# A change to a kernel

A Trainium2 kernel in Tile for eight cores. Each change is traced through the code before it is run; then its result is given, and at the end why.

## The inputs

From the reference program:

~~~python
D_MODEL = 1024
BATCH = 1
SEQ = 1024
DEPTH = 4
N_MIXERS = 3
BLOCK_Q = 128
EPS = 1e-6
GLA_HEADS = 4
GLA_KEY_DIM = D_MODEL // 2
GLA_VAL_DIM = D_MODEL
GLA_DK = GLA_KEY_DIM // GLA_HEADS
GLA_DV = GLA_VAL_DIM // GLA_HEADS
GLA_GATE_RANK = 16
GLA_GATE_NORMALIZER = 16.0
GLA_CHUNK = 64
GLA_IN = 2 * GLA_KEY_DIM + 2 * GLA_VAL_DIM + GLA_GATE_RANK
MLA_HEADS = 16
MLA_Q_RANK = 256
MLA_KV_RANK = 128
MLA_NOPE = 128
MLA_ROPE = 64
MLA_V = 128
MLA_WIDTH = MLA_HEADS * MLA_V
MLA_IN = MLA_Q_RANK + MLA_KV_RANK + MLA_ROPE + MLA_WIDTH
ROPE_THETA = 10000.0
SB_HEADS = 16
SB_HEAD_DIM = 64
SB_WIDTH = SB_HEADS * SB_HEAD_DIM
SB_IN = 4 * SB_WIDTH
N_GLA_LAYERS = (DEPTH + 2) // 3
N_MLA_LAYERS = (DEPTH + 1) // 3
N_SB_LAYERS = DEPTH // 3
kernel_name = "interleaved_gla_mla_stickbreaking_trunk"
_drawn_inputs = setup_float32
def setup_float32(seed: int = 0) -> dict:
    key = jax.random.key(0)
    ks = jax.random.split(key, 20)
    def w(k, shape, fan_in):
        return jax.random.normal(k, shape, jnp.float32) * (fan_in ** -0.5)
    def gain(k, shape):
        return 1.0 + 0.01 * jax.random.normal(k, shape, jnp.float32)
    nA, nB, nC = N_GLA_LAYERS, N_MLA_LAYERS, N_SB_LAYERS
    return {
        "x": jax.random.normal(ks[0], (BATCH, SEQ, D_MODEL), jnp.float32),
        "norm_g": gain(ks[1], (DEPTH, D_MODEL)),
        "final_g": gain(ks[2], (D_MODEL,)),
        "gla_w_in": w(ks[3], (nA, D_MODEL, GLA_IN), D_MODEL),
        "gla_w_gate2": w(ks[4], (nA, GLA_GATE_RANK, GLA_KEY_DIM), GLA_GATE_RANK),
        "gla_b_gate": 0.1 * jax.random.normal(ks[5], (nA, GLA_KEY_DIM), jnp.float32),
        "gla_norm_g": gain(ks[6], (nA, GLA_DV)),
        "gla_w_out": w(ks[7], (nA, GLA_VAL_DIM, D_MODEL), GLA_VAL_DIM),
        "mla_w_in": w(ks[8], (nB, D_MODEL, MLA_IN), D_MODEL),
        "mla_q_norm_g": gain(ks[9], (nB, MLA_Q_RANK)),
        "mla_kv_norm_g": gain(ks[10], (nB, MLA_KV_RANK)),
        "mla_w_uq": w(ks[11], (nB, MLA_Q_RANK, MLA_HEADS * (MLA_NOPE + MLA_ROPE)), MLA_Q_RANK),
        "mla_w_ukv": w(ks[12], (nB, MLA_KV_RANK, MLA_HEADS * (MLA_NOPE + MLA_V)), MLA_KV_RANK),
        "mla_w_out": w(ks[13], (nB, MLA_WIDTH, D_MODEL), MLA_WIDTH),
        "sb_w_in": w(ks[14], (nC, D_MODEL, SB_IN), D_MODEL),
        "sb_w_out": w(ks[15], (nC, SB_WIDTH, D_MODEL), SB_WIDTH),
    }
def setup_float32(seed=0):
    import zlib
    import numpy as np
    out = dict(_drawn_inputs(seed))
    spreads = {}
    factors = {'norm_g': 2.99,
     'final_g': 5.568,
     'gla_norm_g': 6.571,
     'mla_q_norm_g': 8.0,
     'mla_kv_norm_g': 8.0}
    for name, (base, spread) in spreads.items():
        noise = np.random.default_rng([zlib.crc32(name.encode()), seed]).standard_normal(out[name].shape)
        drawn = base * np.exp(spread * noise) if base else spread * noise
        out[name] = __import__('jax').numpy.asarray(drawn.astype(out[name].dtype))
    for name, factor in factors.items():
        out[name] = (out[name] * factor).astype(out[name].dtype)
    return out
def setup_inputs():
    return {k: jnp.asarray(v).astype(jnp.bfloat16) for k, v in setup_float32(0).items()}
~~~

## The kernel

This version passes the check below. Parts that the changes do not touch are left out, as marked.

~~~python
import contextlib
import numpy as np
import ml_dtypes
import concourse.bass as bass
from concourse import mybir
from concourse.libnrt import PhysicalAddress, get_dma_mask_from_physical
from concourse.replica_groups import logical_to_physical_core_id
DT = mybir.dt.bfloat16
H = mybir.dt.float16
F32 = mybir.dt.float32
AF = mybir.ActivationFunctionType
ALU = mybir.AluOpType
AX = mybir.AxisListType
G8 = [list(range(8))]
MESH = ("core_a", "core_b", "hbm")
# ... lines 16 to 53 stand in the diff
    return {
        "x": (None, MESH, None),
        "mla_w_uq": (None, None, MESH),
        "mla_w_ukv": (None, None, MESH),
    }
def _bf(a):
    return np.ascontiguousarray(a).astype(ml_dtypes.bfloat16)
def _consts():
    i = np.arange(128)
    s, t = i[:, None], i[None, :]
    ident = np.eye(128)
# ... lines 65 to 72 left out
    sb_neg = np.where(t <= s, NEG, 0.0)
    ntri = np.where(s >= t, -1.0, 0.0)
    nones = -np.ones((128, 128))
    mend = -(s > t).astype(np.float64) / 16.0
    packed = np.concatenate([ident, 0.5 * ident, m1, cm, mla_neg, sb_neg, ntri, nones, mend, m2], axis=1)
# ... lines 78 to 84 left out
    tab_t = 192.0 ** -0.5 * np.concatenate([np.tile(c64.T, (2, 1)), np.tile(s64.T, (2, 1))], axis=1)
    id16 = np.concatenate([ident, 0.5 * ident, 512.0 * ident, 8.0 * ident], axis=1)
    return _bf(packed), tab_tok.astype(np.float16), tab_t.astype(np.float16), id16.astype(np.float16)
class K:
    pass
# ... lines 90 to 99 left out
def _build(tc, nc, ins, out, wp, ap, kp):
# ... lines 101 to 106 left out
    cur = K()
    @contextlib.contextmanager
    def banks(n1, n2, ns=0):
        with tc.psum_pool(name="ps", bufs=1, reuse_waits="tile") as pp:
            cur.pp, cur.n1, cur.n2, cur.ns = pp, n1, n2, ns
            yield
    def b1(shape, dt=F32):
        return cur.pp.tile(shape, dt, name="b1", tag="b1", bufs=cur.n1)
    def bs(shape, dt=F32):
        return cur.pp.tile(shape, dt, name="bs", tag="bs", bufs=cur.ns)
    def b2(shape, dt=F32):
        return cur.pp.tile(shape, dt, name="b2", tag="b2", bufs=cur.n2)
# ... lines 119 to 122 left out
    def preload(func):
        nc.scalar.activation(dumo[:], dummy[:], func)
    preload(AF.Softplus)
# ... lines 126 to 129 left out
    ident, _, m1, cm, mla_neg, sb_neg, ntri, nones, mend = (cst[:, 128 * i:128 * i + 128] for i in range(9))
    m2 = cst[:, 1152:1160]
    ident16, hident, xident, oident = (cst16[:, 128 * i:128 * i + 128] for i in range(4))
# ... lines 133 to 163 left out
    def s2(i, shape, dt=DT):
        return kp.tile(shape, dt, name=f"s2_{i}", tag=f"s2_{i}", bufs=1)
# ... lines 166 to 169 left out
    def load_gla(j, w):
        win = ins["gla_w_in"][j].rearrange("(k p) n -> p k n", p=128)
        w.a = wp.tile([128, 8, 16], DT, name="gla_a", tag="gla_a")
        small = nc.sync
        small.dma_start(out=w.a[:], in_=win[:, :, 3072:3088])
        w.g2 = wp.tile([17, 512], DT, name="gla_g2", tag="gla_g2")
        small.dma_start(out=w.g2[0:16], in_=ins["gla_w_gate2"][j])
        small.dma_start(out=w.g2[16:17], in_=ins["gla_b_gate"][j:j + 1, :])
        w.gn = wp.tile([128, 256], DT, name="gla_gn", tag="gla_gn")
        w.part = [None] * 4
        for i, lo, n in ((1, 512, 512), (2, 1024, 1024), (0, 0, 512), (3, 2048, 1024)):
            t = wp.tile([128, 8, n], DT, name=f"gla_w{i}", tag=f"gla_w{i}")
            st = 1024 // n
            for k in range(0, 8, st):
                wload(out=t[:, k:k + st], in_=win[:, k:k + st, lo:lo + n])
            w.part[i] = t
            if i == 2 and j == 0:
                wload(out=cst[:, 0:1024], in_=d_pack[:, 0:1024])
            if i == 3:
                nc.sync.dma_start(out=w.gn[:], in_=ins["gla_norm_g"][j:j + 1, :].to_broadcast([128, 256]))
# ... lines 190 to 242 left out
    def load_sb_qkv(w):
# ... lines 244 to 252 left out
        for i in range(2):
            w.v.append(wp.tile([128, 8, 512], DT, name=f"sb_v{i}", tag=f"gla_w{i}"))
# ... lines 255 to 264 left out
    wg0 = K()
    load_gla(0, wg0)
# ... lines 267 to 270 left out
    ws = K()
# ... lines 272 to 274 left out
    def rstd_of(ssq, n, width, eps=EPS):
        ms = kp.tile([128, n], F32, name="ms", tag="ms", bufs=4)
        nc.vector.tensor_scalar(ms[:], ssq, 1.0 / width, eps, op0=ALU.mult, op1=ALU.add)
# ... lines 278 to 280 left out
    def warm(n):
        p = b1([128, 512])
        for i in range(n):
            nc.tensor.matmul(p[:], ident16, cst16[:], start=i == 0, stop=i == n - 1)
    class Norm:
        def __init__(self, gb, slot=None):
            self.gb = gb
            self.ssq = kp.tile([128, 3], F32, name="ssq", tag="ssq")
            self.xg = kp.tile([128, 1024], H, name="xg", tag="xg", bufs=1)
            self.junk = kp.tile([128, 512], DT, name="junk", tag="junk", bufs=1)
            self.part = kp.tile([128, 1], F32, name="part", tag="part")
            if slot is not None:
                self.raw = s2(slot, [128, 8, 128], H)
        def piece(self, i, add, gain=None):
            o, n = SPL[i]
            sl = slice(o, o + n)
            if gain is None:
                gain = self.gb[:, sl]
            if add is not None:
                nc.vector.tensor_tensor(out=x[:, sl], in0=x[:, sl], in1=add, op=ALU.add)
# ... lines 301 to 303 left out
            nc.scalar.activation(self.junk[:, 0:n], src, AF.Square, scale=1.0 / 512, accum_out=self.ssq[:, i:i + 1])
            nc.vector.scalar_tensor_tensor(out=self.xg[:, sl], in0=src, scalar=0.0625, in1=gain,
                                           op0=ALU.mult, op1=ALU.mult)
            if i == 2:
                nc.vector.scalar_tensor_tensor(out=self.part[:], in0=self.ssq[:, 0:1], scalar=EPS / 256,
                                               in1=self.ssq[:, 1:2], op0=ALU.add, op1=ALU.add)
        def tr(self, i):
            o, n = SPL[i]
            c, m = o // 128, n // 128
            pt = b1([128, m, 128], H)
            for k in range(m):
                nc.tensor.transpose(pt[:, k], self.xg[:, 128 * (c + k):128 * (c + k) + 128], ident16)
            if i == 0:
                nc.scalar.copy(self.raw[:, c:c + m], pt[:])
            else:
                nc.vector.tensor_copy(self.raw[:, c:c + m], pt[:])
        def pieces(self, adds, gains=(None,) * 3):
            self.piece(0, adds[0], gains[0])
            self.piece(1, adds[1], gains[1])
            if self.raw is not None:
                self.tr(0)
            self.piece(2, adds[2], gains[2])
            if self.raw is not None:
# ... lines 327 to 329 left out
        def rstd(self):
            self.ms = kp.tile([128, 1], F32, name="ms", tag="ms", bufs=4)
            nc.vector.tensor_tensor(out=self.ms[:], in0=self.ssq[:, 2:3], in1=self.part[:], op=ALU.add)
            self.r = kp.tile([128, 1], F32, name="nrstd", tag="nrstd")
            nc.gpsimd.tensor_tensor(out=self.r[:], in0=self.ms[:], in1=nhalf[:, 0:1], op=ALU.pow)
        def last(self):
            self.tr(2)
            self.dg = kp.tile([128, 128], H, name="ndg", tag="dg", bufs=4)
            nc.vector.tensor_scalar(self.dg[:], ident16, self.r[:], None, op0=ALU.mult)
        def rows(self):
            p = b1([128, 128])
# ... lines 341 to 350 stand in the diff
    def transpose_to(dst, src, n):
        for c in range(0, n, 4):
            m = min(4, n - c)
            pt = b1([128, m, 128], H)
            for i in range(m):
                nc.tensor.transpose(pt[:, i], src[:, 128 * (c + i):128 * (c + i) + 128], ident16)
            if c % 8 == 0:
                nc.vector.tensor_copy(dst[:, c:c + m], pt[:])
            else:
                nc.scalar.copy(dst[:, c:c + m], pt[:])
    def out_proj(lhs, w, groups, gb, slot):
        po = [b1([128, 512]) for _ in range(3)]
        last = groups[-1][-1]
        first = groups[0][0]
        nm = Norm(gb, slot)
        for ks in groups:
            for i, (o, n) in enumerate(SPL):
                for k in ks:
                    nc.tensor.matmul(po[i][:, 0:n], lhs(k), w(k)[:, o:o + n], start=k == first, stop=k == last)
        nm.pieces([po[i][:, 0:n] for i, (o, n) in enumerate(SPL)])
        return nm
    def gla(nm, w, gb, early, slot, hook):
# ... lines 373 to 380 left out
        coll = tc.collective(replica_groups=G8, shared_outs=[rcv[:], sin[:]], sems=2)
        cc = coll.__enter__()
        raw = nm.raw
        pk = b1([128, 512])
        def kmm(ks):
            for k in ks:
                nc.tensor.matmul(pk[:], raw[:, k], w.part[1][:, k], start=k == 0, stop=k == 7)
        nm.last()
        kmm(range(8))
        pa = b1([16, 128])
# ... lines 391 to 397 stand in the diff
        def vmm(o, n, ks):
            if o not in pv:
                pv[o] = b1([128, n])
            for k in ks:
                nc.tensor.matmul(pv[o][:], raw[:, k], w.part[2][:, k, o:o + n], start=k == 0, stop=k == 7)
            if ks[-1] == 7:
                nc.scalar.activation(v[:, o:o + n], pv[o][:], AF.Copy, scale=nm.r[:])
        vmm(0, 512, range(0, 3))
        pz = b1([128, 512])
        nc.tensor.matmul(pz[:], alT[:], w.g2[:], start=True, stop=True)
        sp = s2(10, [128, 512], H)
        nc.scalar.activation(sp[:], pz[:], AF.Softplus, scale=-1.0)
        vmm(0, 512, range(3, 7))
# ... lines 411 to 416 left out
        nc.scalar.activation(ed[:], pd[:], AF.Exp)
        eaux = kp.tile([128, 4, 8], F32, name="eaux", tag="eaux", bufs=1)
        nc.scalar.activation(eaux[:], paux[:], AF.Exp)
        kdec = s2(11, [128, 512], H)
        nc.vector.scalar_tensor_tensor(out=kdec[:], in0=pk[:], scalar=nm.r[:], in1=ed[:], op0=ALU.mult, op1=ALU.mult)
        vmm(0, 512, range(7, 8))
# ... lines 423 to 427 left out
        vmm(512, 256, range(8))
        vmm(768, 256, range(8))
# ... lines 430 to 445 left out
        n = cc.remote_dma_broadcast_einops(rcv[:], snd[:], remote_sem=cc.sems[0], rearrange="R p S c -> S p R c")
        cc.wait_inc(cc.sems[0], n, acquire=[rcv[:]])
        nc.vector.tensor_scalar(cq[:], pc[:], 42.0, -42.0, op0=ALU.min, op1=ALU.max)
        nc.scalar.activation(em[:], cq[:], AF.Exp, scale=-1.0)
        nc.scalar.activation(ep[:], cq[:], AF.Exp)
        pkT, pqT = b1([128, 4, 128]), b1([128, 4, 128])
        for i, p in ((1, pkT), (0, pqT)):
            for h in range(4):
                for k in range(8):
                    nc.tensor.matmul(p[:, h], w.part[i][:, k, 128 * h:128 * h + 128], hT[:, k],
                                     start=k == 0, stop=k == 7)
        kf = s2(16, [128, 4, 128], F32)
        nc.vector.tensor_tensor(out=kf[:], in0=pkT[:], in1=em[:], op=ALU.mult)
# ... lines 459 to 463 left out
        nc.gpsimd.tensor_tensor(out=kx[:, 0], in0=kf[:, :, 0:64],
                                in1=eaux[:, :, 4:5].to_broadcast([128, 4, 64]), op=ALU.mult)
        nc.gpsimd.tensor_tensor(out=klo[:, 0], in0=kf[:], in1=khi[:, 0], op=ALU.subtract)
        nc.vector.tensor_copy(snd2[:, 1], rcvb[:, 0, 0:128])
        for r in range(2, 8):
            for e in range(2):
                sl = slice(64 * e, 64 * e + 64)
                nc.vector.scalar_tensor_tensor(out=snd2[:, r, sl], in0=snd2[:, r - 1, sl],
                                               scalar=rcv[:, r - 1, 64:65], in1=rcvb[:, r - 1, sl],
                                               op0=ALU.mult, op1=ALU.add)
        n = cc.remote_dma_broadcast_einops(sin[:], snd2[:], remote_sem=cc.sems[1], rearrange="R p S c -> S p R c")
        cc.wait_inc(cc.sems[1], n, acquire=[sin[:]])
# ... lines 476 to 486 left out
        sgT = s2(4, [128, 8, 128], H)
        pgs = {}
        gates = []
        def gate(m0, n):
            for m in range(m0, m0 + n):
# ... lines 492 to 497 left out
                if m - c == 3:
                    th = s2(5, [128, 4, 128], H) if c == 0 else s2(11, [128, 4, 128], H)
# ... lines 500 to 508 left out
        def gate_ends():
            while gates:
                c, th, p = gates.pop(0)
# ... lines 512 to 539 left out
        ogT = kp.tile([128, 8, 128], H, name="ogT", tag="hT")
# ... lines 541 to 553 left out
        rs.append(rstd_of(gssq[:, 0:2], 2, 256.0))
        squares(1)
        og_of(0)
        rs.append(rstd_of(gssq[:, 2:4], 2, 256.0))
# ... lines 558 to 562 left out
        if early == 4:
            warm(3)
        pts = [b1([128, 4, 128]) for _ in range(2)]
        for k in range(8):
            nc.tensor.matmul(pts[k // 4][:, k % 4], og[:, 128 * k:128 * k + 128], dgs[k // 2][:], start=True, stop=True)
        for b in range(2):
            nc.vector.tensor_tensor(out=ogT[:, 4 * b:4 * b + 4], in0=pts[b][:], in1=sgT[:, 4 * b:4 * b + 4], op=ALU.mult)
        warm(4)
        return out_proj(lambda k: ogT[:, k], lambda k: w.out[:, k], [list(range(8))], gb, slot)
    def gate_T(hT, wgt, c, dst):
        pg = b1([128, 4, 128])
        for i in range(4):
            for k in range(8):
                nc.tensor.matmul(pg[:, i], wgt[:, k, 128 * (c + i):128 * (c + i) + 128], hT[:, k],
                                 start=k == 0, stop=k == 7)
        th = s2(11 + (c // 4) % 2, [128, 4, 128], H)
        nc.scalar.activation(th[:], pg[:], AF.Tanh, scale=0.5)
        def end():
            nc.vector.scalar_tensor_tensor(out=dst, in0=th[:], scalar=1.0, in1=pg[:], op0=ALU.add, op1=ALU.mult)
        return end
    def mla(nm, w):
        latT = wp.tile([128, 4, 8, 128], H, name="latT", tag="gla_w1")
        coll = tc.collective(replica_groups=G8, shared_outs=[latT[:]], sems=2)
        cc = coll.__enter__()
# ... lines 587 to 589 left out
        def lmm(p, o, ks):
            for k in ks:
                nc.tensor.matmul(p[:], nm.raw[:, k], w.lat[:, k, o:o + 256], start=k == 0, stop=k == 7)
        nm.last()
# ... lines 594 to 596 left out
        nc.vector.tensor_scalar(epx[:], nm.ms[:], EPS, None, op0=ALU.mult)
# ... lines 598 to 601 left out
        sgT = [s2(15 + i, [128, 8, 128], H) for i in range(2)]
        def lat_T(a):
            pt = b2([128, 2, 128], H)
            for i in range(2):
                o = 256 * a + 128 * i
                nc.tensor.transpose(pt[:, i], lat[:, o:o + 128], ident16)
            if a:
                nc.scalar.copy(lsnd[:, 2:4], pt[:])
            else:
                nc.vector.tensor_copy(lsnd[:, 0:2], pt[:])
        nc.scalar.activation(junk[:, 0:128], plA[:, 0:128], AF.Square, accum_out=ssq[:, 1:2])
        nc.scalar.activation(junk[:], plB[:], AF.Square, accum_out=ssq[:, 0:1])
        nm.rows()
        rA = rstd_of(ssq[:, 1:2], 1, 128.0, epx[:])
        for t, o in ((t1, 0), (t2, 64)):
            nc.vector.scalar_tensor_tensor(out=t[:], in0=plA[:, 128 + o:192 + o], scalar=nm.r[:], in1=w.tok[:, o:o + 64],
                                           op0=ALU.mult, op1=ALU.mult)
        for i in range(2):
            nc.vector.tensor_tensor(out=lat[:, 384 + 64 * i:448 + 64 * i], in0=t1[:], in1=t2[:], op=ALU.add)
        nc.vector.scalar_tensor_tensor(out=lat[:, 256:384], in0=plA[:, 0:128], scalar=rA[:], in1=w.gkv[:],
                                       op0=ALU.mult, op1=ALU.mult)
# ... lines 623 to 629 stand in the diff
            n = cc.remote_dma_broadcast_einops(latT[:, 2 * i:2 * i + 2], lsnd[:, 2 * i:2 * i + 2],
                                               remote_sem=cc.sems[i], repeat="R p k t -> S p k R t")
        for i in (1, 0):
            cc.wait_inc(cc.sems[i], n, acquire=[latT[:, 2 * i:2 * i + 2]])
        coll.__exit__(None, None, None)
        cfg.behind = cc.last_trigger
        load_mla_rest(w)
        load_sb_qkv(ws)
        load_gain(3)
        lt = latT[:].rearrange("p k r t -> p k (r t)")
# ... lines 640 to 644 left out
        vv = [s2(13 + i, [128, 4, 256], H) for i in range(2)]
        wv = w.ukv[:].rearrange("p (h x) -> p h x", h=2)[:, :, 128:256]
        rec, osnds = [], []
        for h in range(2):
            osnds.append(s2(9 + 2 * h, [128, 8, 128], H))
            rec.append(s2(10 + 2 * h, [128, 8, 128], H))
        T_KV, T_Q = 1.2, 2.8
        COL = 0.000513
        ops = []
        def op(fn, durs, deps=(), **kw):
            o = Op(fn, durs, deps, **kw)
            ops.append(o)
            return o
        def copy(dst, src, scale=None):
            def fn(eng):
                if eng == "act":
                    if scale is None:
                        nc.scalar.copy(dst(), src())
                    else:
                        nc.scalar.mul(dst(), src(), scale)
                elif scale is None:
                    nc.vector.tensor_copy(dst(), src())
                else:
                    nc.vector.tensor_scalar(dst(), src(), scale, None, op0=ALU.mult)
            return fn
        def evac(n, dst, src, dep, scale=None, prio=0, engs=("act", "dve")):
            durs = {"act": 0.055 + 0.00083 * n, "dve": 0.07 + 0.00104 * n}
            o = op(copy(dst, src, scale), {e: durs[e] for e in engs}, [dep], prio=prio)
            dep.frees.append(o)
            return o
        def mm_k(h, c, t):
            def fn(eng):
# ... lines 677 to 679 left out
            return fn
        def mm_v(i, t):
            def fn(eng):
# ... lines 683 to 687 left out
            return fn
        def mm_q(wt, o, c, t):
            def fn(eng):
# ... lines 691 to 693 left out
            return fn
        KP = [[None] * 2 for _ in range(2)]
        QP = [[None] * 2 for _ in range(2)]
        QR = [[None] * 2 for _ in range(2)]
        VP = [None] * 4
        def add_k(h, c, prio):
            t = K()
            o = op(mm_k(h, c, t), {"pe": 512 * COL}, acq="b1", after=T_KV, prio=prio)
            KP[h][c] = evac(512, lambda: kn[h][:, 512 * c:512 * c + 512], lambda: t.p[:], o, prio=prio)
        def add_v(i, prio):
            t = K()
# ... lines 705 to 710 left out
        def add_rope(c, prio):
# ... lines 712 to 714 left out
            for i, (wt, off) in enumerate(((w.qr, 0), (w.qs, 1024))):
                t = K()
                o = op(mm_q(wt, 0, c, t), {"pe": 1024 * COL}, acq="b1", after=T_Q, prio=prio)
                def mul(eng, t=t, i=i, off=off):
                    d = s2((6 if c else 8) - 1 + i, [128, 512], H)
                    setattr(ts, "ab"[i], d)
                    nc.vector.tensor_tensor(out=d[:], in0=t.p[:], in1=w.tab[:, off + 512 * c:off + 512 * c + 512], op=ALU.mult)
# ... lines 722 to 724 left out
            for h in range(2):
                def add(eng, h=h):
                    hs = slice(64 * h, 64 * h + 64)
# ... lines 728 to 746 left out
        def add_unit(u):
            h, i = units[u]
            nk = 128 * (i + 1)
            T = st[u]
            qs = slice(128 * i, 128 * i + 128)
            big = i > 3
            def scores(eng):
                T.ps = b2([128, 1024])
                for c in range(0, nk, 512):
                    e = min(nk, c + 512)
                    nc.tensor.matmul(T.ps[:, c:e], qn[h][:, qs], kn[h][:, c:e], start=True, stop=False)
                    nc.tensor.matmul(T.ps[:, c:e], qr[h][:, qs], lt[:, 3, c:e], start=False, stop=e != nk)
                nc.tensor.matmul(T.ps[:, nk - 128:nk], ident, mla_neg, start=False, stop=True)
            def rowmax(eng):
                T.nb = kp.tile([128, 1], F32, name="nb", tag="nb", bufs=4)
                nc.vector.tensor_reduce(T.nb[:], T.ps[:, 0:nk], axis=AX.X, op=ALU.max, negate=True)
            def expu(eng):
                T.pe = s2(5 + u % 2, [128, 1024], H)
                T.ls = kp.tile([128, 1], F32, name="ls", tag="ls", bufs=4)
                nc.scalar.activation(T.pe[:, 0:nk], T.ps[:, 0:nk], AF.Exp, bias=T.nb[:], accum_out=T.ls[:])
            def diag(eng):
                rc = kp.tile([128, 1], F32, name="rc", tag="rc", bufs=4)
                nc.vector.reciprocal(rc[:], T.ls[:])
                T.dg = kp.tile([128, 128], H, name="dg", tag="dg", bufs=4)
                nc.vector.tensor_scalar(T.dg[:], hident, rc[:], None, op0=ALU.mult)
            p = 10 * u
            ks = [KP[h][c] for c in range(2) if 512 * c < nk]
            T.s = op(scores, {"pe": COL * (2 * nk + 128)}, ks + [QP[h][i // 4], QR[h][i // 4]],
                     acq="b2", prio=p)
# ... lines 776 to 805 left out
            def pv(eng):
                T.po = b1([128, 128])
                for j in range(i + 1):
                    nc.tensor.matmul(T.po[:], vv[j // 4][:, j % 4, 128 * h:128 * h + 128], T.ptt[:, j],
                                     start=j == 0, stop=j == i)
            T.pv = op(pv, {"pe": COL * nk}, T.evs + VP, acq="b1", prio=p + 6)
            OE[h].append(evac(128, lambda: osnds[h][:, i], lambda: T.po[:], T.pv, prio=p + 7))
        for u in range(NU):
            add_unit(u)
        def gated(h):
            for i in range(2):
                nc.vector.tensor_tensor(out=rec[h][:, 4 * i:4 * i + 4], in0=rec[h][:, 4 * i:4 * i + 4],
                                        in1=sgT[i][:].rearrange("p (r h) t -> p r h t", h=2)[:, :, h], op=ALU.mult)
        def add_gate(m, after, prio):
            t = K()
            b, r = m // 8, m % 8
            def mm(eng):
                t.p = b1([128, 128])
                for k in range(8):
                    nc.tensor.matmul(t.p[:], w.g[b][:, k, 128 * r:128 * r + 128], hT[:, k], start=k == 0, stop=k == 7)
            def act(eng):
                t.th = kp.tile([128, 128], H, name="th1", tag="th1")
                nc.scalar.activation(t.th[:], t.p[:], AF.Tanh, scale=0.5)
            def end(eng):
                nc.vector.scalar_tensor_tensor(out=sgT[b][:, r], in0=t.th[:], scalar=1.0, in1=t.p[:],
                                               op0=ALU.add, op1=ALU.mult)
            o = op(mm, {"pe": 0.53}, acq="b1", after=after, prio=prio, pen=0.05)
            a = op(act, {"act": 0.17}, [o] + gates[-1:], prio=prio + 1)
            e = op(end, {"dve": 0.21}, [a], prio=prio + 1)
            o.frees.append(e)
            gates.append(e)
        gates = []
        by_head = [[], []]
        for n, m in enumerate((0, 2, 1, 3, 4, 6, 8, 10, 12, 14, 5, 7, 9, 11, 13, 15)):
            add_gate(m, 0.0 if m < 4 else 7.0 + 3.2 * ((m - 4) // 4), 500 + 2 * n)
            by_head[m % 2].append(gates[-1])
        def add_out(c, dep):
            t = K()
            def mm(eng):
# ... lines 845 to 847 left out
            def add(eng):
                nc.vector.tensor_tensor(out=x[:, c:c + 256], in0=x[:, c:c + 256], in1=t.p[:], op=ALU.add)
            o = op(mm, {"pe": 1.05}, [dep], acq="b1", prio=600, pen=0.3)
            o.frees.append(op(add, {"dve": 0.34}, [o], prio=601))
        for h in range(2):
            def exchange(eng, h=h):
                with tc.collective(replica_groups=G8, shared_outs=[rec[h][:]], sems=1) as cc:
                    n = cc.remote_dma_broadcast_einops(rec[h][:], osnds[h][:], remote_sem=cc.sems[0],
                                                       rearrange="R p S t -> S p R t")
                    cc.wait_inc(cc.sems[0], n, acquire=[rec[h][:]])
            xo = op(exchange, {"pool": 0.1}, OE[h], delay=2.5)
            if h == 1:
                op(lambda eng: gated(1), {"dve": 0.7}, [xo] + by_head[1], prio=400)
            else:
                g0 = op(lambda eng: gated(0), {"dve": 0.7}, [xo] + by_head[0], prio=400)
# ... lines 863 to 865 left out
        run_ops(ops, {"b1": 4, "b2": 2})
        return rec, gated
    def mla_out(w, rec, gated, gb):
        load_sb_out(ws)
        load_gla_out(wg1, 1, "slotC1")
        ks = [2 * r + 1 for r in range(8)]
        return out_proj(lambda k: rec[k % 2][:, k // 2], lambda k: w.out[k // 2][:, k % 2], [ks], gb, 9)
    def sbk(nm, w, gb):
        rk, rq, rv = s2(3, [128, 8, 128], H), s2(2, [128, 8, 128], H), s2(13, [128, 8, 128], H)
        def exchange(dst, src):
            with tc.collective(replica_groups=G8, shared_outs=[dst[:]], sems=1) as cc:
                n = cc.remote_dma_broadcast_einops(dst[:], src[:], remote_sem=cc.sems[0], rearrange="R p S t -> S p R t")
                cc.wait_inc(cc.sems[0], n, acquire=[dst[:]])
        preload(AF.Softplus)
        snd = s2(4, [128, 8, 128], H)
        pks = [b1([128, 4, 128]) for _ in range(2)]
        def kmm(i, ks):
            for k in ks:
                nc.tensor.matmul(pks[i // 4][:, i % 4], w.k[:, k, 128 * i:128 * i + 128], nm.raw[:, k],
                                 start=k == 0, stop=k == 7)
        nm.last()
# ... lines 887 to 893 stand in the diff
            if c == 0:
                for i in range(5, 8):
                    kmm(i, range(8))
        exchange(rk, snd)
        snd = s2(14, [128, 8, 128], H)
        for c in (0, 4):
            p = b1([128, 4, 128])
            for i in range(4):
                for k in range(8):
                    nc.tensor.matmul(p[:, i], w.q[:, k, 128 * (c + i):128 * (c + i) + 128], hT[:, k],
                                     start=k == 0, stop=k == 7)
            if c == 0:
                nc.scalar.mul(snd[:, c:c + 4], p[:], 0.125)
            else:
# ... lines 908 to 920 stand in the diff
        sps = [[None] * 8 for _ in range(2)]
        acc = [[None] * 8 for _ in range(2)]
        for h in range(2):
            groups = [(0, 1), (2, 3, 4), (5, 6, 7)]
            for gi, g in enumerate(groups):
                n = sum(1024 - 128 * j for j in g)
                t = wp.tile([128, n], H, name=f"sp{h}{gi}", tag=f"slotD{4 + 2 * h + gi}") if gi < 2 else s2(h, [128, n], H)
                o = 0
                for j in g:
                    sps[h][j] = t[:, o:o + 1024 - 128 * j]
                    o += 1024 - 128 * j
            for gi, g in enumerate([(0, 1), (2, 3, 4, 5, 6)]):
                n = sum(896 - 128 * j for j in g)
                t = wp.tile([128, n], H, name=f"acc{h}{gi}", tag=f"slotD{2 * h + gi}")
                o = 0
                for j in g:
                    acc[h][j] = t[:, o:o + 896 - 128 * j]
                    o += 896 - 128 * j
# ... lines 939 to 1032 stand in the diff
        nc.vector.memset(ones[:], 1.0)
        gp = [b1([128, 512]) for _ in range(2)]
        for c in range(2):
            nc.tensor.matmul(gp[c][:], ones[0:1], g0row[:, 512 * c:512 * c + 512], start=True, stop=True)
        nm = Norm(None, 13)
        nm.pieces([None] * 3, [gp[o // 512][:, o % 512:o % 512 + n] for o, n in SPL])
        nc.gpsimd.tensor_copy(x[:], xb[:])
        nm = gla(nm, wg0, gB[1], 0, 9, lambda: mla_swaps(wm))
    wg1 = K()
    with banks(4, 2):
        rec, gated = mla(nm, wm)
    with banks(8, 0):
        nm = mla_out(wm, rec, gated, gB[2])
    load_gain(4)
    with banks(6, 1):
        nm = sbk(nm, ws, gB[3])
    preload(AF.Softplus)
# ... lines 1050 to 1052 left out
    fin = K()
    def open_final():
        ya.extend(wp.tile([128, 8, w], DT, name=f"ya{i}", tag=f"slotD{i}") for i in range(NP))
        fin.coll = tc.collective(replica_groups=G8, shared_outs=[t[:] for t in ya], sems=NP)
        fin.cc = fin.coll.__enter__()
    with banks(8, 0):
        nm = gla(nm, wg1, gB[4], 4, None, open_final)
    y = kp.tile([128, 1024], DT, name="y", tag="h", bufs=1)
    nc.vector.tensor_scalar(y[:], nm.xg[:], nm.r[:], None, op0=ALU.mult)
    for arm in tc.SwitchCoreId([mybir.EngineType.Pool], n=512):
# ... lines 1063 to 1067 left out
        for i in range(NP):
            fin.cc.remote_dma(ya[i][:, rank], y[:, w * i:w * i + w], remote_sem=fin.cc.sems[i], pid=to.pnc,
                              routing_id=to.rid, dma_engine_mask=masks[rank])
        if rank == 0:
            for i in range(NP):
                fin.cc.wait_inc(fin.cc.sems[i], sum(bin(m).count("1") for m in masks), acquire=[ya[i][:]])
# ... lines 1074 to 1077 left out
~~~

## The check

Each version is built for the chip and then run in the instruction-level simulator with its race detector on. The run must end, and the outputs must be finite and agree with the reference within bounds. A version can fail by a data race, a semaphore race, a deadlock, NaN or inf, wrong values, a read of memory that it has not written, or a refusal by the build. The simulator fills memory that was never written with NaN and refuses most reads of bytes that still belong to an earlier tile. Tile gives a tile its slot at its first write; tiles of one tag take their slots in the order in which the code first writes them, while other ready work may be reordered; a deadlock over slots is found when the kernel is built.

## Change 1, to the kernel above

~~~diff
--- before.py
+++ after.py
@@ -16,38 +16,47 @@
 EPS = 1e-6
 NEG = -1e30
 class Op:
-    def __init__(self, fn, durs, deps=(), acq=None, prio=0, delay=0.0, after=0.0, pen=0.0):
-        self.fn, self.durs, self.deps, self.acq = fn, durs, list(deps), acq
-        self.prio, self.delay, self.after, self.pen = prio, delay, after, pen
+    def __init__(self, fn, durs, deps=(), acq=None, prio=0, delay=0.0, after=0.0, pen=0.0, kind=128):
+        self.fn, self.durs, self.deps = fn, durs, list(deps)
+        self.acq = (acq, 1) if isinstance(acq, str) else acq
+        self.prio, self.delay, self.after, self.pen, self.kind = prio, delay, after, pen, kind
         self.frees, self.end, self.eng = [], None, None
 def run_ops(ops, slots):
     lat = lambda a, b: 0.0 if a == b else 0.2 if a == "pe" else 0.07
     free = {"pe": 0.0, "act": 0.0, "dve": 0.0, "pool": 0.0}
     held = {k: [None] * n for k, n in slots.items()}
     todo = list(ops)
+    kind = 128
+    def slot_end(h):
+        return max((f.end for f in h.frees), default=0.0) if h else 0.0
     while todo:
         best = None
         for op in todo:
             if any(d.end is None for d in op.deps):
                 continue
             ready = op.after
+            taken = []
             if op.acq is not None:
-                k = [i for i, h in enumerate(held[op.acq]) if h is None or all(f.end is not None for f in h.frees)]
-                if not k:
+                cls, n = op.acq
+                k = [i for i, h in enumerate(held[cls]) if h is None or all(f.end is not None for f in h.frees)]
+                if len(k) < n:
                     continue
-                ends = {i: max((f.end for f in held[op.acq][i].frees), default=0.0) if held[op.acq][i] else 0.0 for i in k}
-                slot = min(k, key=lambda i: ends[i])
-                ready = max(ready, ends[slot] + 0.07)
+                taken = sorted(k, key=lambda i: slot_end(held[cls][i]))[:n]
+                ready = max(ready, max(slot_end(held[cls][i]) for i in taken) + 0.07)
             for eng, dur in op.durs.items():
                 t = max([free[eng], ready] + [d.end + d.delay + lat(d.eng, eng) for d in op.deps])
+                if eng == "pe" and op.kind != kind:
+                    t += 0.11
                 key = (round((t + op.pen) / 0.04), op.prio, t + dur)
                 if best is None or key < best[0]:
-                    best = (key, op, eng, t, dur, slot if op.acq is not None else None)
-        _, op, eng, t, dur, slot = best
+                    best = (key, op, eng, t, dur, taken)
+        _, op, eng, t, dur, taken = best
         op.end, op.eng = t + dur, eng
         free[eng] = t + dur
-        if slot is not None:
-            held[op.acq][slot] = op
+        if eng == "pe":
+            kind = op.kind
+        for i in taken:
+            held[op.acq[0]][i] = op
         op.fn(eng)
         todo.remove(op)
 def input_shard_spec():
@@ -341,10 +350,10 @@
             nc.tensor.matmul(p[:], ones[:], self.dg[:], start=True, stop=True)
             rB = self.rB = ap.tile([128, 128], F32, name="rB", tag="rB")
             nc.scalar.copy(rB[:], p[:])
-        def norm_T(self, eng):
+        def norm_T(self, *engs):
             rB = self.rB
             hT = kp.tile([128, 8, 128], H, name="hT", tag="hT")
-            for c in (0, 4):
+            for c, eng in zip((0, 4), engs):
                 eng.tensor_tensor(out=hT[:, c:c + 4], in0=self.raw[:, c:c + 4],
                                         in1=rB[:].unsqueeze(1).to_broadcast([128, 4, 128]), op=ALU.mult)
             return hT
@@ -391,7 +400,7 @@
         for k in range(8):
             nc.tensor.matmul(pa[:], w.a[:, k], raw[:, k], start=k == 0, stop=k == 7)
         nm.rows()
-        hT = nm.norm_T(nc.gpsimd)
+        hT = nm.norm_T(nc.gpsimd, nc.gpsimd)
         nc.vector.tensor_tensor(out=alT[0:16], in0=pa[:], in1=nm.rB[0:16], op=ALU.mult)
         pv = {}
         v = s2(3, [128, 1024], H)
@@ -623,7 +632,7 @@
         rB = rstd_of(ssq[:, 0:1], 1, 256.0, epx[:])
         nc.vector.scalar_tensor_tensor(out=lat[:, 0:256], in0=plB[:], scalar=rB[:], in1=w.gq[:],
                                        op0=ALU.mult, op1=ALU.mult)
-        hT = nm.norm_T(nc.vector)
+        hT = nm.norm_T(nc.vector, nc.vector)
         lat_T(1)
         lat_T(0)
         for i in (1, 0):
@@ -887,7 +896,7 @@
         for i in range(5):
             kmm(i, range(8))
         nm.rows()
-        hT = nm.norm_T(nc.gpsimd)
+        hT = nm.norm_T(nc.gpsimd, nc.vector)
         for c in (0, 4):
             nc.vector.tensor_tensor(out=snd[:, c:c + 4], in0=pks[c // 4][:],
                                     in1=nm.rB[:].unsqueeze(1).to_broadcast([128, 4, 128]), op=ALU.mult)
@@ -908,13 +917,6 @@
                 nc.vector.tensor_scalar(snd[:, c:c + 4], p[:], 0.125, None, op0=ALU.mult)
         exchange(rq, snd)
         vsnd = s2(16, [128, 8, 128], H)
-        def vproj(c, ks, p):
-            for k in ks:
-                nc.tensor.matmul(p[:], hT[:, k], w.v[c][:, k], start=k == 0, stop=k == 7)
-            if ks[-1] == 7:
-                nc.vector.tensor_copy(vsnd[:, 4 * c:4 * c + 4], p[:].rearrange("p (a b) -> p a b", a=4))
-        pvg = b2([128, 2, 512])
-        vproj(0, range(8), pvg[:, 0])
         kT, qT = rk[:].rearrange("p r t -> p (r t)"), rq[:].rearrange("p r t -> p (r t)")
         vv = rv
         sgT = s2(15, [128, 8, 128], H)
@@ -939,94 +941,159 @@
         def chunks(j):
             lo = 128 * j
             return [(lo, 512), (512, 1024)] if lo < 512 else [(lo, 1024)]
-        def scores(j, c, e, stop):
-            pss = [b1([128, 512]) for _ in range(2)]
-            diag = c == 128 * j
+        T_QK = 3.3
+        COL = 0.000513
+        ops = []
+        def op(fn, durs, deps=(), **kw):
+            o = Op(fn, durs, deps, **kw)
+            ops.append(o)
+            return o
+        zero = nc.gpsimd.to_reg(0.0)
+        def causal(t):
+            nc.gpsimd.affine_select(out=t, in_=t, pattern=[[1, 128]], base=0, channel_multiplier=-1,
+                                    compare_op=ALU.is_gt, fill=zero)
+        def scores(T, j, c, e, stop):
+            T.p = [b1([128, 512]) for _ in range(2)]
             for h in range(2):
                 hs = slice(64 * h, 64 * h + 64)
-                nc.tensor.matmul(pss[h][:, 0:e - c], kT[hs, 128 * j:128 * j + 128], qT[hs, c:e],
-                                 start=True, stop=stop and not diag)
-            if diag:
-                for h in range(2):
-                    nc.tensor.matmul(pss[h][:, 0:128], ident, sb_neg, start=False, stop=stop)
-            return pss
-        pga = []
-        def gate_mm(m):
-            if not pga:
-                pga.append(b1([128, 512]))
-            for k in range(8):
-                nc.tensor.matmul(pga[0][:, 128 * m:128 * m + 128], w.g[:, k, 128 * m:128 * m + 128], hT[:, k],
-                                 start=k == 0, stop=k == 7)
-        fill = [lambda i=i: vproj(1, range(2 * i, 2 * i + 2), pvg[:, 1]) for i in range(4)]
-        fill += [lambda m=m: gate_mm(m) for m in range(4)]
+                nc.tensor.matmul(T.p[h][:, 0:e - c], kT[hs, 128 * j:128 * j + 128], qT[hs, c:e], start=True, stop=stop)
+        V = K()
+        vops = []
+        for c in range(2):
+            for i in range(2):
+                def vmm(eng, c=c, i=i):
+                    if c == i == 0:
+                        V.p = b2([128, 2, 512])
+                    for k in range(4 * i, 4 * i + 4):
+                        nc.tensor.matmul(V.p[:, c], hT[:, k], w.v[c][:, k], start=k == 0, stop=k == 7)
+                vops.append(op(vmm, {"pe": 1.05}, vops[-1:], acq="b2" if c == i == 0 else None, prio=500 + len(vops)))
+            def vev(eng, c=c):
+                nc.vector.tensor_copy(vsnd[:, 4 * c:4 * c + 4], V.p[:, c].rearrange("p (a b) -> p a b", a=4))
+            vops[0].frees.append(op(vev, {"dve": 0.61}, [vops[-1]], prio=5))
+        def vx(eng):
+            exchange(rv, vsnd)
+            load_gla(1, wg1)
+        vdone = op(vx, {"pool": 0.1}, vops[0].frees, delay=2.6)
+        G = [K(), K()]
+        gops = [[], []]
+        for m in range(8):
+            def gmm(eng, m=m):
+                if m % 4 == 0:
+                    G[m // 4].p = b1([128, 4, 128])
+                for k in range(8):
+                    nc.tensor.matmul(G[m // 4].p[:, m % 4], w.g[:, k, 128 * m:128 * m + 128], hT[:, k],
+                                     start=k == 0, stop=k == 7)
+            g = gops[m // 4]
+            g.append(op(gmm, {"pe": 0.53}, (gops[0] + gops[1])[-1:], acq="b1" if m % 4 == 0 else None,
+                        after=2.5, prio=600 + m))
+        SP = {}
+        AC = {}
+        soft = []
+        n1 = 0
         for j in range(7, -1, -1):
             lo = 128 * j
-            if j == 3:
-                exchange(rv, vsnd)
-                load_gla(1, wg1)
+            SP[j] = [[], []]
             for c, e in chunks(j):
-                pss = scores(j, c, e, True)
-                if fill:
-                    fill.pop(0)()
+                T = K()
+                o = op(lambda eng, T=T, j=j, c=c, e=e: scores(T, j, c, e, True), {"pe": COL * (e - c)},
+                       acq=("b1", 2), after=T_QK, prio=10 * n1, kind=64)
                 for h in range(2):
-                    nc.scalar.activation(sps[h][j][:, c - lo:e - lo], pss[h][:, 0:e - c], AF.Softplus)
+                    def sf(eng, T=T, j=j, c=c, e=e, h=h, lo=lo):
+                        nc.scalar.activation(sps[h][j][:, c - lo:e - lo], T.p[h][:, 0:e - c], AF.Softplus)
+                    f = op(sf, {"act": 0.07 + 0.00083 * (e - c)}, [o], prio=10 * n1 + 1)
+                    o.frees.append(f)
+                    soft.append(f)
+                    SP[j][h].append(f)
+                    if c == lo:
+                        SP[j][h].append(op(lambda eng, h=h, j=j: causal(sps[h][j][:, 0:128]), {"pool": 0.3}, [f],
+                                           prio=10 * n1 + 2))
+                n1 += 1
             if j < 7:
                 for h in range(2):
-                    nc.gpsimd.tensor_copy(acc[h][j][:, 0:128], sps[h][j + 1][:, 0:128])
-                    if j < 6:
+                    def ac0(eng, h=h, j=j):
+                        nc.gpsimd.tensor_copy(acc[h][j][:, 0:128], sps[h][j + 1][:, 0:128])
+                    def ac1(eng, h=h, j=j):
                         nc.vector.tensor_tensor(out=acc[h][j][:, 128:], in0=sps[h][j + 1][:, 128:],
                                                 in1=acc[h][j + 1], op=ALU.add)
-        for f in fill:
-            f()
-        pot = b2([128, 1024])
-        th = s2(12, [128, 4, 128], H)
+                    AC[j, h] = [op(ac0, {"pool": 0.25}, SP[j + 1][h], prio=10 * n1 + 3)]
+                    if j < 6:
+                        AC[j, h].append(op(ac1, {"dve": 0.07 + 0.0006 * (768 - 128 * j)}, SP[j + 1][h] + AC[j + 1, h],
+                                           prio=10 * n1 + 3))
+        table = op(lambda eng: preload(AF.Exp), {"act": 1.4}, soft, prio=900)
+        for b in range(2):
+            t = K()
+            def th(eng, b=b, t=t):
+                t.th = s2(11 + b, [128, 4, 128], H)
+                nc.scalar.activation(t.th[:], G[b].p[:], AF.Tanh, scale=0.5)
+            def end(eng, b=b, t=t):
+                nc.vector.scalar_tensor_tensor(out=sgT[:, 4 * b:4 * b + 4], in0=t.th[:], scalar=1.0, in1=G[b].p[:],
+                                               op0=ALU.add, op1=ALU.mult)
+            a = op(th, {"act": 0.48}, [table, gops[b][-1]], prio=950)
+            gops[b][0].frees.append(op(end, {"dve": 0.61}, [a], prio=950))
         pairs = [(j, c, e) for j in range(8) for c, e in chunks(j)]
-        def full_scores(j, c, e):
+        osnd = s2(9, [128, 8, 128], H)
+        P = K()
+        pvs = []
+        evs = []
+        for u, (j, c, e) in enumerate(pairs):
             lo = 128 * j
-            pss = scores(j, c, e, False)
+            n = e - c
+            T = K()
             accl = max(c, lo + 128)
             has = j < 7 and accl < e
+            q = 1000 + 10 * u
+            def tails(eng, T=T, j=j, c=c, e=e, lo=lo, accl=accl, has=has):
+                for h in range(2):
+                    nc.tensor.matmul(T.p[h][:, 0:e - c], ntri, sps[h][j][:, c - lo:e - lo], start=False, stop=not has)
+                if has:
+                    for h in range(2):
+                        nc.tensor.matmul(T.p[h][:, accl - c:e - c], nones, acc[h][j][:, accl - lo - 128:e - lo - 128],
+                                         start=False, stop=True)
+            s_op = op(lambda eng, T=T, j=j, c=c, e=e: scores(T, j, c, e, False), {"pe": COL * n}, acq=("b1", 2), prio=q,
+                      kind=64, after=T_QK)
+            s_op.deps += soft
+            t_op = op(tails, {"pe": COL * (2 * n + (2 * (e - accl) if has else 0))},
+                      [s_op] + [f for h in range(2) for f in SP[j][h] + (AC[j, h] if j < 7 else [])], prio=q + 1)
+            T.a = [None, None]
+            aops = []
             for h in range(2):
-                nc.tensor.matmul(pss[h][:, 0:e - c], ntri, sps[h][j][:, c - lo:e - lo], start=False, stop=not has)
-            if has:
+                def ex(eng, T=T, h=h, n=n, u=u):
+                    T.a[h] = s2(5 + 2 * h + u % 2, [128, 512], H)
+                    nc.scalar.activation(T.a[h][:, 0:n], T.p[h][:, 0:n], AF.Exp)
+                x_op = op(ex, {"act": 0.07 + 0.00083 * n}, [t_op, table] + ([pvs[u - 2]] if u > 1 else []), prio=q + 2)
+                s_op.frees.append(x_op)
+                aops.append(x_op)
+                if c == lo:
+                    aops.append(op(lambda eng, T=T, h=h: causal(T.a[h][:, 0:128]), {"pool": 0.3}, [x_op], prio=q + 3))
+            def pv(eng, T=T, j=j, c=c, e=e):
+                if j == 0 and c == 0:
+                    P.o = b2([128, 8, 128])
                 for h in range(2):
-                    nc.tensor.matmul(pss[h][:, accl - c:e - c], nones, acc[h][j][:, accl - lo - 128:e - lo - 128],
-                                     start=False, stop=True)
-            return pss
-        AHEAD = 2
-        osnd = s2(9, [128, 8, 128], H)
-        def o_evac(c):
-            nc.vector.tensor_scalar(osnd[:, 4 * c:4 * c + 4],
-                                    pot[:, 512 * c:512 * c + 512].rearrange("p (a b) -> p a b", a=4),
-                                    0.5, None, op0=ALU.mult)
-        queue = [full_scores(*p) for p in pairs[:AHEAD]]
-        for u, (j, c, e) in enumerate(pairs):
-            pss = queue.pop(0)
-            aT = [s2(5 + 2 * h + u % 2, [128, 512], H) for h in range(2)]
-            for h in range(2):
-                nc.scalar.activation(aT[h][:, 0:e - c], pss[h][:, 0:e - c], AF.Exp)
-            if u == 0:
-                nc.scalar.activation(th[:].rearrange("p a b -> p (a b)"), pga[0][:], AF.Tanh, scale=0.5)
-                nc.vector.scalar_tensor_tensor(out=sgT[:, 0:4].rearrange("p a b -> p (a b)"),
-                                               in0=th[:].rearrange("p a b -> p (a b)"), scalar=1.0, in1=pga[0][:],
-                                               op0=ALU.add, op1=ALU.mult)
-            if u + AHEAD < len(pairs):
-                queue.append(full_scores(*pairs[u + AHEAD]))
-            for h in range(2):
-                nc.tensor.matmul(pot[64 * h:64 * h + 64, c:e], vv[:, j, 64 * h:64 * h + 64], aT[h][:, 0:e - c],
-                                 start=j == 0, stop=j == (3 if e == 512 else 7))
-            if j == 3 and e == 512:
-                o_evac(0)
+                    for i in range(c // 128, e // 128):
+                        nc.tensor.matmul(P.o[:, i, 64 * h:64 * h + 64], T.a[h][:, 128 * i - c:128 * i - c + 128],
+                                         rv[:, j, 64 * h:64 * h + 64], start=j == 0, stop=j == i)
+            pvs.append(op(pv, {"pe": 2 * (n // 128) * 0.034}, aops + [vdone] + pvs[-1:], prio=q + 4,
+                          acq="b2" if u == 0 else None))
+            if (j, e) in ((3, 512), (7, 1024)):
+                b = j // 4
+                def oev(eng, b=b):
+                    if eng == "dve":
+                        nc.vector.tensor_scalar(osnd[:, 4 * b:4 * b + 4], P.o[:, 4 * b:4 * b + 4], 0.5, None, op0=ALU.mult)
+                    else:
+                        nc.scalar.mul(osnd[:, 4 * b:4 * b + 4], P.o[:, 4 * b:4 * b + 4], 0.5)
+                evs.append(op(oev, {"dve": 0.61, "act": 0.48}, [pvs[-1]], prio=q + 5))
+                pvs[0].frees.append(evs[-1])
+        run_ops(ops, {"b1": 6, "b2": 1})
+        assert len(evs) == 2
         orcv = s2(10, [128, 8, 128], H)
-        o_evac(1)
-        with tc.collective(replica_groups=G8, shared_outs=[orcv[:]], sems=1) as cc:
-            n = cc.remote_dma_broadcast_einops(orcv[:], osnd[:], remote_sem=cc.sems[0], rearrange="R p S t -> S p R t")
-            cc.wait_inc(cc.sems[0], n, acquire=[orcv[:]])
-        gate_T(hT, w.g, 4, sgT[:, 4:8])()
-        warm(6)
+        exchange(orcv, osnd)
+        warm(9)
         ogT = kp.tile([128, 8, 128], H, name="sogT", tag="hT")
         for c in (0, 4):
-            nc.vector.tensor_tensor(out=ogT[:, c:c + 4], in0=orcv[:, c:c + 4], in1=sgT[:, c:c + 4], op=ALU.mult)
+            pt = b1([128, 4, 128], H)
+            for i in range(4):
+                nc.tensor.transpose(pt[:, i], orcv[:, c + i], ident16)
+            nc.vector.tensor_tensor(out=ogT[:, c:c + 4], in0=pt[:], in1=sgT[:, c:c + 4], op=ALU.mult)
         return out_proj(lambda k: ogT[:, k], lambda k: w.out[:, k], [list(range(8))], gb, 13)
     with banks(8, 0):
         ones = ap.tile([128, 128], H, name="ones")
~~~

### Trace

1. The hunks in order.
   - `Op`/`run_ops`: `acq` may now ask for n slots, and a PE change of `kind` costs 0.11.
   - `norm_T(*engs)`: one engine per half of `hT`. The gla and mla callers keep their engines, and `sbk` uses gpsimd then vector.
   - `sbk`: `vproj` and `pvg` go. They become ops on `V.p` (b2, two banks).
   - Scores, softplus, acc, gates, tails, exp and pv become ops. The `sb_neg` matmul goes, and `causal` (`affine_select` on Pool) is applied to `sps` and to `T.a`.
   - The output accumulates in `P.o`, [128, 8, 128] F32, with queries on partitions. `osnd`/`orcv` turn token-major, and transposes are added before `ogT`.

2. `run_ops` slots. Does `slot_end` or an empty `frees` release a slot early? Every acquiring op gets its `frees` before `run_ops`: both softplus ops for first-pass scores, both exps for second-pass scores, `end` for gates, the two `vev` for `V.p`, and the two `evs` for `P.o`. Each slot is therefore reused only after its last reader has been issued. String `acq` values from mla become `(acq, 1)`. This closes.

3. Can the list get stuck, leaving `best` as None? b1 has 6 slots. The two gate tiles may hold 2 until `table`, which needs all of `soft`; 4 remain, and a score takes 2.
   - In the second pass every `s_op` has the same deps, so `t` is equal and `prio` takes u in order.
   - Exp u needs `pvs[u - 2]`, and at most three scores are outstanding, so the oldest always advances.
   - b2: pv 0 needs `vdone`, which follows both `vev`, so `V.p` is free by then.
   No cycle appears. PSUM is 6 + 2 = 8 banks, as before.

4. `norm_T`: `zip((0, 4), engs)` needs two engines, and all three callers give two. The gpsimd half reads `raw` and `rB`, both SBUF. Legal.

5. `vx` calls `exchange(rv, vsnd)` and then `load_gla(1, wg1)`, which overwrites tags `gla_w0`/`gla_w1` that `w.v` uses. `vx` depends on both `vev`, so all `vmm` reads are issued first. Tile orders the new writes behind them. Closed.

6. First pass. Scores now lack the mask, so `sps[h][j][:, 0:128]` holds softplus of unmasked z until `causal` runs. The predicate is -p + t > 0, so t > s is kept, the complement of `np.where(t <= s, NEG, 0.0)`. `ac0`, `ac1` and `t_op` depend on `SP[j][h]`, which includes the select. The f16 softplus is about z and stays finite. Whether `to_reg(0.0)` suits `fill` is not in printed lines.

7. Tails, pair (0, 0, 512): `accl` = 128, and `acc[h][0]` columns 0:384 go to PSUM 128:512. Last pair (7, 896, 1024): `has` is False and `ntri` stops. The slices match the removed code.

8. The diagonal of exp. What does column t <= s hold before `ex`? `ntri` has -1 where s' >= s, so out[s, t] = z[s, t] minus the sum of `sps[s', t]` over s' >= s. For t <= s every such s' has t <= s', and those entries were set to 0 by `causal`. `nones` starts at `accl`, which is at least `lo + 128`, so it does not touch these columns. The masked score reaching exp is therefore bare z. Before, `sb_neg` made it -1e30 and exp gave 0.

9. How large is z? `norm_g` is about 2.99 and `sb_w_in` has fan-in scaling, so q and k entries have a spread near 3. Over 64 channels, 9 · 8 · 0.125 gives z a spread near 9. `T.a[h]` is `s2(..., H)`, float16, whose largest finite value is 65504, reached at z near 11.1. That is about 1.2 spreads, so roughly one masked entry in ten passes it, with 8256 such entries per diagonal block.
   `nc.scalar.activation(T.a[h][:, 0:n], T.p[h][:, 0:n], AF.Exp)` computes in fp32 and writes float16, so these entries become inf. There is no clamp, unlike gla's `cq` with its ±42. This already happens at u = 0, columns 0:128.

10. Is the inf removed before use? `causal(T.a[h][:, 0:128])` follows and `pv` depends on it through `aops`. A pure select puts 0 over the inf, so `pv` would read finite values. The inf is nevertheless written to SBUF and read by Pool: non-finite on the way. The unmasked entries have z minus softplus(z) at most 0, so they stay in range.

11. `P.o` banks. One i takes 128 F32 = 512 B, so i = 0..3 share bank 0 and i = 4..7 share bank 1. At j = 0, c = 0 the loop issues h = 0, i = 0..3, then h = 1, i = 0..3, all with `start=j == 0`, all on 128 partitions. The Trainium skill's PSUM page says a first-flag matmul clears the written bits of the whole 2 KiB bank in the quadrants it writes. After the eighth, only i = 3, h = 1 has bits set.

12. j = 1, columns 128..512, `start` False: i = 1, h = 0 finds clear bits and overwrites the j = 0 partial sum. The same holds for i = 1, h = 1, for i = 2, and for i = 3, h = 0. i = 0 is complete after j = 0, so its data survive. Bank 1 repeats this at (0, 512, 1024): i = 4..7 lose j = 0, except i = 7, h = 1. The removed code gave each head its own 64-partition half and one group per bank, so it had no such overlap.

13. How visible is that? Stick-breaking weight sits on recent keys, so far blocks lose almost nothing. Query 128, however, has only keys of block 0 (the diagonal is strict), so its whole attention output is overwritten with 0, in both heads and on every core. The next few queries lose part. These are finite wrong values in a few tokens.

14. Remaining places. `gmm` and `vmm` close each group before the next begins in a bank. `oev` for b = 0 follows pair (3, 384, 512), the last writer of bank 0. `osnd[t, S, c]` through `exchange` gives tokens by source core, and f16 transposes into an f16 b1 tile with `ident16` restore channels on partitions. `th` tags s2_11/12 and `T.a` tags s2_5..8 are distinct from `osnd` (9) and `orcv` (10).

15. Weighing. Two faults stand. The exp of unmasked diagonal scores overflows float16 at the first diagonal block, on every schedule, before any `pv`. The shared-bank first flags then drop the j = 0 sums, which only the final comparison sees. The inf is met first; if a masked inf on the way were tolerated, wrong values would follow. The forecast is a failure by inf.

Verdict before the run: it produces NaN or inf (chance of passing: 9 in 100).

### Result

The version produced NaN or inf.

~~~text
concourse.bass_interp.WorkerFailure: Worker process crashed during simulation: 1 (exit code 1), 4 (exit code 1), 5 (exit code 1), 6 (exit code 1), 7 (exit code 1), 8 (exit code 1)
Worker 1 raised bass_rust.NonfiniteError: s2_5_2127 has 866 nonfinite elements, 5.28564453125%
(The other workers' errors are in this exception's `raised`, and on stderr.)
~~~

## Trying a fix

Step 9 found it: 866 is 5.28564453125% of 16384, one 128 by 128 block; s2_5 is head 0's T.a at even u. The diagonal needs sb_neg before Exp, since a select afterwards is late. Steps 11 and 12: P.o needs one first flag per bank, ordered before its groups.

~~~diff
--- before.py
+++ after.py
@@ -958,4 +958,7 @@
                 hs = slice(64 * h, 64 * h + 64)
                 nc.tensor.matmul(T.p[h][:, 0:e - c], kT[hs, 128 * j:128 * j + 128], qT[hs, c:e], start=True, stop=stop)
+            if not stop and c == 128 * j:
+                for h in range(2):
+                    nc.tensor.matmul(T.p[h][:, 0:128], ident, sb_neg, start=False, stop=False)
         V = K()
         vops = []
@@ -1069,8 +1072,13 @@
                 if j == 0 and c == 0:
                     P.o = b2([128, 8, 128])
+                    zt = kp.tile([128, 128], H, name="zt", tag="dg", bufs=4)
+                    nc.vector.memset(zt[:], 0.0)
+                    for b in range(2):
+                        nc.tensor.matmul(P.o[:, 4 * b:4 * b + 4].rearrange("p a b -> p (a b)"), zt[:], cst16[:],
+                                         start=True, stop=False)
                 for h in range(2):
                     for i in range(c // 128, e // 128):
                         nc.tensor.matmul(P.o[:, i, 64 * h:64 * h + 64], T.a[h][:, 128 * i - c:128 * i - c + 128],
-                                         rv[:, j, 64 * h:64 * h + 64], start=j == 0, stop=j == i)
+                                         rv[:, j, 64 * h:64 * h + 64], start=False, stop=j == i)
             pvs.append(op(pv, {"pe": 2 * (n // 128) * 0.034}, aops + [vdone] + pvs[-1:], prio=q + 4,
                           acq="b2" if u == 0 else None))
~~~

With -1e30 added before the tails, Exp gives 0 on and below the diagonal, so nothing overflows. The zero product sets all written bits of both P.o banks and overlaps every later output, so each block adds onto it in order. The zero tile reuses tag dg, with four slots and the same shape, and needs no new space. What remains is a race or slot conflict in the operation list that the overflow hid. Chance of passing: 80 in 100.

The patched version stopped with an error in the simulator.

~~~text
concourse.bass_interp.WorkerFailure: Worker process crashed during simulation: 3 (exit code 1), 4 (exit code 1), 7 (exit code 1)
Worker 3 raised RuntimeError: I-2156: start=False matmul into b2_2150 outside an open accumulation group in that PSUM bank (none started, already stopped, or the data belongs to another group): missing start=True?
(The other workers' errors are in this exception's `raised`, and on stderr.)
~~~

### A second try, on top of the first

The overflow is gone, and the first patch fell short: it opened one group per bank of P.o but kept a stop per query block. At pair (0, 0, 512), h = 0 and i = 0 meet stop=j == i, which closes the group that the zero product opened over bank 0. The next block, i = 1, then has start=False in a bank already stopped, the second reason that the message lists for b2_2150, likely P.o. A bank must stay open until its last block: pair (3, 384, 512) for bank 0 and (7, 896, 1024) for bank 1. So every pv product takes stop=False, and a second zero product over the whole bank carries the stop. The whole-bank product overlaps every block and comes after all of them.

~~~diff
--- before.py
+++ after.py
@@ -1074,4 +1074,5 @@
                     zt = kp.tile([128, 128], H, name="zt", tag="dg", bufs=4)
                     nc.vector.memset(zt[:], 0.0)
+                    P.z = zt
                     for b in range(2):
                         nc.tensor.matmul(P.o[:, 4 * b:4 * b + 4].rearrange("p a b -> p (a b)"), zt[:], cst16[:],
@@ -1080,5 +1081,9 @@
                     for i in range(c // 128, e // 128):
                         nc.tensor.matmul(P.o[:, i, 64 * h:64 * h + 64], T.a[h][:, 128 * i - c:128 * i - c + 128],
-                                         rv[:, j, 64 * h:64 * h + 64], start=False, stop=j == i)
+                                         rv[:, j, 64 * h:64 * h + 64], start=False, stop=False)
+                if (j, e) in ((3, 512), (7, 1024)):
+                    b = j // 4
+                    nc.tensor.matmul(P.o[:, 4 * b:4 * b + 4].rearrange("p a b -> p (a b)"), P.z[:], cst16[:],
+                                     start=False, stop=True)
             pvs.append(op(pv, {"pe": 2 * (n // 128) * 0.034}, aops + [vdone] + pvs[-1:], prio=q + 4,
                           acq="b2" if u == 0 else None))
~~~

Each bank now has one start, one stop and only open additions between, and both ends overlap every block, so their order is fixed. The closing product adds zero and precedes oev, which reads the same bytes. The zero tile stays live longer in tag dg, but the next norm needs only another of its four slots. The remaining risk is a check that ties a group to its exact output region, although the narrower nones product in T.p already ran. Chance of passing: 80 in 100.

The patched version passed the check.

The run confirms the two patches together; no run tested the zero products alone, and the patched version was not run on a chip. The mask and the single first flag cure both faults. The second patch settles the checker's group only, as `last_mm` has no observable effect on the chip. Given up: the second pass without `sb_neg`. Still to mend: `causal(T.a[h][:, 0:128])` is now redundant, and the op durations omit the added matmuls.

## Why change 1 failed

Exp has to fit its output dtype at every entry that is read afterwards, masked ones included: float16 ends at 65504. The old kernel put -1e30 on those entries through `sb_neg`, so exp gave 0.

The second rule is about the bank. A first flag clears the written bits of the whole bank in the quadrants written, so groups that stay open together in one bank and quadrant may have one first flag, on the matmul issued there first. The checker adds that a matmul without a start, called as `pv` calls it here, needs a group still open in its bank in the quadrants written, so where these have one first flag the stop belongs to the last such matmul there. The removed code kept each head on its own 64 partitions, one group per bank.

The bank-flag fault is separate, and the PSUM page shows it corrupting data. The inf itself is stopped by the checker; on a chip it would do no harm, provided the select replaces masked entries before `pv` reads them (not run).

The trace in hindsight. The forecast was right. Steps 8 and 9 decided it, and the estimate of "roughly one masked entry in ten" matches 866 of 8256, or 10.5 %. Step 9's spread near 9 was an estimate, which that count supports. Step 6 left the `to_reg` fill open; the build accepted it.

Steps 11 to 13 named a second fault, the repeated first flags in one bank. The patched version does not have it: `start` is set once per bank, on a zero product that comes before the blocks. No run showed its effect on the values. The first try's run did show the checker's rule on open groups, which no step had applied to the `stop=j == i` of `P.o`. Step 15 is therefore wrong that only the final comparison sees the dropped sums: the message shows that the simulator also checks the groups of a bank, so had the inf been tolerated, an error of that check was likelier than the wrong values forecast in steps 13 and 15 (not run).

To carry over. When a mask added before an exp is replaced by a select after it, work out what the masked entries hold and whether exp of them fits the output dtype, since the overflow happens before the select removes it.
